# A change to a kernel

A Trainium2 kernel in Tile. Each change is traced through the code before it is run; then its result is given, and at the end why.

## The inputs

From the reference program:

~~~python
D_MODEL = 1024
BATCH = 1
SEQ = 2048
DEPTH = 1
N_HEADS = 16
HEAD_DIM = D_MODEL // N_HEADS
N_MIXERS = 2
CHUNK = 64
LEFT_CHUNKS = 8
BAND = (LEFT_CHUNKS + 1) * CHUNK
REL_CLIP = 128
N_REL = (CHUNK - 1) + REL_CLIP + 1
Q_BLOCK = 128
D_FF = int(math.ceil(D_MODEL * 8 / 3 / 256) * 256)
N_A_LAYERS = (DEPTH + N_MIXERS - 1) // N_MIXERS
RMS_EPS = 1e-6
kernel_name = "hybrid_chunkattn_stickbreak_trunk"
_drawn_inputs = setup_inputs
def setup_inputs(seed: int = 0) -> dict:
    key = jax.random.key(seed)
    ks = jax.random.split(key, 12)
    d, f = D_MODEL, D_FF
    nrm = lambda k, shape, fan: jax.random.normal(k, shape, jnp.float32) * (fan ** -0.5)
    gain = lambda k: 1.0 + 0.02 * jax.random.normal(k, (DEPTH, d), jnp.float32)
    return {
        "x": jax.random.normal(ks[0], (BATCH, SEQ, d), jnp.float32),
        "g_pre_mix": gain(ks[1]),
        "g_post_mix": gain(ks[2]),
        "w_qkv": nrm(ks[3], (DEPTH, d, 3 * d), d),
        "w_o": nrm(ks[4], (DEPTH, d, d), d),
        "rel_bias": 0.5 * jax.random.normal(ks[5], (N_A_LAYERS, N_HEADS, N_REL), jnp.float32),
        "g_pre_ffn": gain(ks[6]),
        "g_post_ffn": gain(ks[7]),
        "w_gate": nrm(ks[8], (DEPTH, d, f), d),
        "w_up": nrm(ks[9], (DEPTH, d, f), d),
        "w_down": nrm(ks[10], (DEPTH, f, d), f),
    }
def setup_inputs(seed=0):
    import zlib
    import numpy as np
    out = dict(_drawn_inputs(seed))
    spreads = {}
    factors = {'g_post_mix': 3.414, 'g_pre_ffn': 3.305, 'g_post_ffn': 4.957}
    for name, (base, spread) in spreads.items():
        noise = np.random.default_rng([zlib.crc32(name.encode()), seed]).standard_normal(out[name].shape)
        drawn = base * np.exp(spread * noise) if base else spread * noise
        out[name] = __import__('jax').numpy.asarray(drawn.astype(out[name].dtype))
    for name, factor in factors.items():
        out[name] = (out[name] * factor).astype(out[name].dtype)
    return out
~~~

## The kernel

This version passes the check below.

~~~python
from contextlib import ExitStack
import concourse.bass as bass
import concourse.tile as tile
from concourse import mybir
from concourse._compat import with_exitstack
from concourse.masks import make_identity
F32 = mybir.dt.float32
F32R = mybir.dt.float32r
AF = mybir.ActivationFunctionType
ALU = mybir.AluOpType
PSUM = bass.MemoryType.PSUM
DRAM = bass.MemoryType.DRAM
P = 128
D = 1024
SEQ = 2048
NH = 16
NPAIR = NH // 2
DFF = 2816
KT = D // P
HALF = 512
GROUP = 2 * HALF
NG = SEQ // GROUP
NF = DFF // P
LEFT = 4
N_REL = 192
EXT = 768
EPS = 1e-6
BIG = 1.0e38
C512 = 0.216
C256 = 0.110
QK_COST = 2 * KT * 3 * C512
V_COST = 4 * KT * 3 * C256
@with_exitstack
def trunk(
    ctx: ExitStack,
    tc: tile.TileContext,
    x: bass.AP,
    gains: bass.AP,
    w_a: bass.AP,
    w_o: bass.AP,
    rel_bias: bass.AP,
    w_gu: bass.AP,
    w_d: bass.AP,
    out: bass.AP,
):
    nc = tc.nc
    pe, act, dve, pool, sp = nc.tensor, nc.scalar, nc.vector, nc.gpsimd, nc.sync
    const = ctx.enter_context(tc.tile_pool(name="const", bufs=1))
    dram = ctx.enter_context(tc.tile_pool(name="dram", bufs=1, space=DRAM))
    wp = ctx.enter_context(tc.tile_pool(name="wp", bufs=2))
    hp = ctx.enter_context(tc.tile_pool(name="hp", bufs=2))
    xp = ctx.enter_context(tc.tile_pool(name="xp", bufs=2))
    ps = ctx.enter_context(tc.tile_pool(name="ps", bufs=2, space=PSUM))
    ident = const.tile([P, P], F32, name="ident")
    make_identity(nc, ident)
    neg_half = const.tile([P, 1], F32, name="neg_half")
    dve.memset(neg_half, -0.5)
    ones = const.tile([P, 1], F32, name="ones")
    dve.memset(ones, 1.0)
    gt = const.tile([P, 4, KT], F32, name="gt")
    sp.dma_start(gt, gains)
    PRE_MIX, POST_MIX, PRE_FFN, POST_FFN = range(4)
    x1_d = [dram.tile([P, KT, HALF], F32, name=f"x1_{i}") for i in range(2 * NG)]
    attn_d = [[dram.tile([P, HALF], F32, name=f"attn_{p}_{i}") for p in range(NPAIR)] for i in range(2 * NG)]
    khist_d = [[dram.tile([P, 2, HALF], F32, name=f"kh_{p}_{g}") for p in range(NPAIR)] for g in range(NG - 1)]
    vhist_d = [[dram.tile([P, 4, 256], F32, name=f"vh_{j}_{g}") for j in range(NPAIR // 2)] for g in range(NG - 1)]
    n_bounce = [0]
    ext_d = dram.tile([NH, EXT], F32, name="ext_d")
    with tc.tile_pool(name="extp", bufs=1) as extp:
        ext = extp.tile([NH, EXT], F32, name="ext")
        dve.memset(ext, 0.0)
        sp.dma_start(ext[:, 64 : 64 + N_REL], rel_bias)
        dve.tensor_copy(
            ext[:, 64 + N_REL :],
            ext[:, 63 + N_REL : 64 + N_REL].to_broadcast([NH, EXT - 64 - N_REL]),
        )
        sp.dma_start(ext_d, ext)
    plan = []
    for g in range(NG):
        plan += [w_a[n] for n in range(3 * NPAIR // 2)]
        plan += [w_o[c] for c in range(4)] * 2
    for g in range(NG):
        for c in range(NF // 2):
            plan += [w_gu[2 * c], w_gu[2 * c + 1], w_d[c]]
    ready = []
    def fetch():
        n = len(ready)
        if n == len(plan):
            return
        hi = wp.tile([P, 2048], F32R, tag="whi", name=f"whi_{n}")
        lo = wp.tile([P, 2048], F32R, tag="wlo", name=f"wlo_{n}")
        for c in range(2):
            s = slice(c * 1024, c * 1024 + 1024)
            raw = wp.tile([P, 1024], F32, tag="raw", name=f"raw_{n}_{c}", bufs=1)
            sp.dma_start(raw, plan[n][:, s])
            act.activation(hi[:, s], raw, AF.Copy)
            dve.tensor_tensor(lo[:, s], raw, hi[:, s].bitcast(F32), op=ALU.subtract)
        ready.append((hi, lo))
    taken = [0]
    def take(kk, ahead=True):
        n = taken[0]
        taken[0] += 1
        if len(ready) == n:
            fetch()
        if ahead:
            fetch()
        return tuple(w.rearrange("p (k c) -> p k c", k=kk) for w in ready[n])
    def products(pt, a_hi, a_lo, b_hi, b_lo, first, last):
        pe.matmul(pt, a_hi, b_hi, start=first, stop=False)
        pe.matmul(pt, a_hi, b_lo, start=False, stop=False)
        pe.matmul(pt, a_lo, b_hi, start=False, stop=last)
    def scratch(name):
        return xp.tile([P, 640], F32, tag="sc", name=name, bufs=4)
    def add_square(src, total, first, eng):
        if first:
            act.activation(total, src, AF.Square)
            return
        sq = scratch("sq")[:, :HALF]
        act.activation(sq, src, AF.Square)
        eng.tensor_tensor(total, total, sq, op=ALU.add)
    def rstd_rows(total, dst):
        pt = ps.tile([P, 4, P], F32, tag="mm", name="pssq")
        for b in range(4):
            pe.transpose(pt[:, b, :], total[:, b * P : b * P + P], ident)
        m = const.tile([P, 4], F32, tag="ms", name="ms", bufs=2)
        dve.reduce_sum(m, pt, axis=mybir.AxisListType.X)
        dve.tensor_scalar(m, m, 1.0 / D, EPS, op0=ALU.mult, op1=ALU.add)
        r = const.tile([P, 4], F32, tag="rs", name="rs", bufs=2)
        pool.tensor_tensor(r, m, neg_half.to_broadcast([P, 4]), op=ALU.pow)
        d = dram.tile([4, P], F32, name=f"rstd_{n_bounce[0]}")
        n_bounce[0] += 1
        sp.dma_start(d.rearrange("b t -> t b"), r)
        e = d[0:1, 0:1]
        sp.dma_start(dst, bass.AP(tensor=e.tensor, offset=e.offset, ap=[[0, P], [1, HALF]]))
    class Prep:
        def __init__(self, src, gain):
            self.src, self.gain = src, gain
        def load(self, eng=None):
            t = xp.tile([P, 10 * HALF], F32, tag="big", name="prep", bufs=1)
            self.t = t.rearrange("p (k c) -> p k c", k=10)
            for k in range(KT):
                sp.dma_start(self.t[:, k, :], self.src[:, k, :])
                add_square(self.t[:, k, :], self.t[:, 8, :], k == 0, eng or pool)
        def rstd(self):
            rstd_rows(self.t[:, 8, :], self.t[:, 9, :])
        def write(self, name):
            ht = hp.tile([P, 2, KT, HALF], F32R, tag="ht", name=name)
            for k in range(KT):
                h = self.t[:, k, :]
                dve.scalar_tensor_tensor(
                    h, h, gt[:, self.gain, k : k + 1], self.t[:, 9, :], op0=ALU.mult, op1=ALU.mult
                )
                act.activation(ht[:, 0, k, :], h, AF.Copy)
                dve.tensor_tensor(ht[:, 1, k, :], h, ht[:, 0, k, :].bitcast(F32), op=ALU.subtract)
            return ht
    class Post:
        def __init__(self, y, nrm, gain, res, dst):
            self.y, self.gain, self.res, self.dst = y, gain, res, dst
            self.total = nrm
        def square(self, dt, src, eng=None):
            add_square(src, self.total, dt == 0, eng or pool)
        def rstd(self):
            rstd_rows(self.total, self.total)
        def write(self, eng=None):
            for dt in range(KT):
                y = self.y[dt]
                io = xp.tile([P, HALF], F32, tag="io", name="res", bufs=3)
                sp.dma_start(io, self.res[:, dt, :])
                dve.scalar_tensor_tensor(
                    y, y, gt[:, self.gain, dt : dt + 1], self.total, op0=ALU.mult, op1=ALU.mult
                )
                (eng or pool).tensor_tensor(io, io, y, op=ALU.add)
                sp.dma_start(self.dst[:, dt, :], io)
    heads = (slice(0, 64), slice(64, 128))
    phase = {}
    hts = {}
    ats = {}
    qs, ks, vs, bias = {}, {}, {}, {}
    def bias_tile(h):
        t = phase["ap"].tile([P, 640], F32, tag="bias", name=f"bias{h}", bufs=3)
        e = ext_d[h : h + 1, 0:1]
        sp.dma_start(t, bass.AP(tensor=e.tensor, offset=e.offset, ap=[[1, P], [1, 640]]))
        pool.memset(t[0:64, 0:64], -BIG)
        pool.memset(t[64:128, 576:640], -BIG)
        return t
    def v_job(g, s, j, whi, wlo):
        ap, ht = phase["ap"], hts[s]
        if s == 0 and g > 0:
            v = ap.tile([P, 4, 256], F32, tag="v", name=f"vh_{g}_{j}", bufs=5)
            sp.dma_start(v, vhist_d[g - 1][j])
            vs[g, -1, j] = v
        v = ap.tile([P, 4, 256], F32, tag="v", name=f"v_{g}_{s}_{j}", bufs=5)
        for t2 in range(2):
            pt = ps.tile([P, 2, 256], F32, tag="mm", name="pv_")
            for u in range(2):
                c = slice((2 * t2 + u) * P, (2 * t2 + u) * P + P)
                for k in range(KT):
                    products(
                        pt[:, u, :], ht[:, 0, k, c], ht[:, 1, k, c], whi[:, k, :], wlo[:, k, :],
                        k == 0, k == KT - 1,
                    )
                    yield 3 * C256
            act.activation(v[:, 2 * t2 : 2 * t2 + 2, :], pt, AF.Copy)
        vs[g, s, j] = v
        if s == 1 and g + 1 < NG:
            sp.dma_start(vhist_d[g][j], v)
    def qk_job(g, s, p, whi, wlo, middle=None, end=None):
        ap, ht = phase["ap"], hts[s]
        q = ap.tile([P, 4, HALF], F32R, tag="q", name=f"q_{g}_{s}_{p}", bufs=2)
        here = slice((s + 1) * HALF, (s + 2) * HALF)
        a, b = heads
        for which in range(2):
            pt = ps.tile([P, HALF], F32, tag="mm", name="pqk")
            c = slice(which * P, which * P + P)
            for k in range(KT):
                products(
                    pt, whi[:, k, c], wlo[:, k, c], ht[:, 0, k, :], ht[:, 1, k, :], k == 0, k == KT - 1
                )
                yield 3 * C512
                if which == 0 and k == KT // 2 and middle:
                    middle()
            if which == 0:
                for h, own in enumerate(heads):
                    act.activation(q[a, h, :], pt[own, :], AF.Copy, scale=0.125)
                    dve.scalar_tensor_tensor(
                        q[a, 2 + h, :], pt[own, :], 0.125, q[a, h, :].bitcast(F32),
                        op0=ALU.mult, op1=ALU.subtract,
                    )
                    act.activation(q[b, h, :], pt[own, :], AF.Copy, scale=0.125)
            else:
                if end:
                    end()
                if s == 0:
                    kk = ap.tile([P, 2, 3 * HALF], F32R, tag="k", name=f"k_{g}_{p}", bufs=2)
                    ks[g, p] = kk
                    if g > 0:
                        sp.dma_start(kk[:, :, 0:HALF].bitcast(F32), khist_d[g - 1][p])
                kk = ks[g, p]
                for h, own in enumerate(heads):
                    act.activation(kk[a, h, here], pt[own, :], AF.Copy)
                    dve.tensor_tensor(
                        kk[b, h, here], pt[own, :], kk[a, h, here].bitcast(F32), op=ALU.subtract
                    )
        qs[g, s, p] = q
        if s == 1 and g + 1 < NG:
            sp.dma_start(khist_d[g][p], kk[:, :, here].bitcast(F32))
    class Attend:
        def __init__(self, g, s, p):
            self.g, self.s, self.p = g, s, p
            self.prev = (g, s) != (0, 0)
            self.sc = {}
            self.pT = None
        def blocks(self, ib):
            if not self.prev:
                return [(r, r) for r in range(ib + 1)]
            return [(r, 4 - ib + r if r <= ib else r - 1 - ib) for r in range(5)]
        def scores(self, ib):
            g, s, p = self.g, self.s, self.p
            ap = phase["ap"]
            if (g, p, "bias") not in bias:
                bias[g, p, "bias"] = [bias_tile(2 * p + h) for h in range(2)]
            q, kk = qs[g, s, p], ks[g, p]
            low, cols = heads[0], slice(ib * P, ib * P + P)
            if self.prev:
                n, k0 = 640, s * HALF + ib * P
                cuts = [(P, 512, 768), (768, 1024, 1408)]
            else:
                n, k0 = (ib + 1) * P, HALF
                cuts = [(0, n), (512, 512 + n)]
            st = phase["psa"].tile([P, 3 * HALF], F32, tag="S", name="st", bufs=1)
            for h in range(2):
                c0 = cuts[h][0]
                for a, b in zip(cuts[h][:-1], cuts[h][1:]):
                    key = slice(k0 + a - c0, k0 + b - c0)
                    pe.matmul(st[:, a:b], q[:, h, cols], kk[:, h, key], start=True, stop=False)
                    pe.matmul(st[:, a:b], q[low, 2 + h, cols], kk[low, h, key], start=False, stop=True)
            for h in range(2):
                c0 = cuts[h][0]
                sc = scratch("sc")
                nmax = ap.tile([P, 1], F32, tag="nmax", name="nmax", bufs=4)
                rows = ap.tile([P, 2], F32, tag="rows", name="rows", bufs=4)
                t = bias[g, p, "bias"][h]
                rev = t[:, n - 1 :: -1] if n == 640 else t[:, 0:n][:, ::-1]
                dve.tensor_tensor_reduce(
                    out=sc[:, :n], in0=st[:, c0 : c0 + n], in1=rev, scale=-1.0, scalar=3.0e38,
                    op0=ALU.add, op1=ALU.min, accum_out=nmax,
                )
                act.activation(
                    sc[:, :n], sc[:, :n], AF.Exp, bias=nmax, scale=-1.0, accum_out=rows[:, 0:1]
                )
                dve.reciprocal(rows[:, 1:2], rows[:, 0:1])
                pool.tensor_scalar(
                    sc[:, :n], sc[:, :n], rows[:, 1:2], 1.0, op0=ALU.mult, op1=ALU.mult
                )
                self.sc[ib, h] = sc
        def transposed(self, ib, fill):
            if self.pT is None:
                t = xp.tile([P, 10 * HALF], F32, tag="big", name="pT", bufs=1)
                self.pT = t.rearrange("p (h r q) -> p h r q", h=2, r=5)
            cols = slice(ib * P, ib * P + P)
            sc = [self.sc.pop((ib, h)) for h in range(2)]
            blocks = self.blocks(ib)
            for h in range(2):
                part = blocks[:4]
                tt = phase["psa"].tile([P, 4, P], F32, tag="tt", name="tt", bufs=2)
                for u, (r, b) in enumerate(part):
                    pe.transpose(tt[:, u, :], sc[h][:, b * P : b * P + P], ident)
                dst = self.pT[:, h, 0 : len(part), cols]
                if h == 0:
                    dve.tensor_copy(dst, tt[:, : len(part), :])
                else:
                    act.activation(dst, tt[:, : len(part), :], AF.Copy)
            fill()
            if self.prev:
                r, b = blocks[4]
                tt = phase["psa"].tile([P, 4, P], F32, tag="tt", name="tt", bufs=2)
                for h in range(2):
                    pe.transpose(tt[:, h, :], sc[h][:, b * P : b * P + P], ident)
                dve.tensor_copy(self.pT[:, :, 4, cols], tt[:, 0:2, :])
        def output(self):
            g, s, p = self.g, self.s, self.p
            j = p // 2
            cur = vs[g, s, j]
            before = (vs[g, 0, j] if s else vs.get((g, -1, j))) if self.prev else None
            terms = [(0, cur, 0, 0, HALF)]
            for r in range(1, 5 if self.prev else 4):
                if self.prev:
                    terms.append((r, before, r - 1, 0, r * P))
                if r < 4:
                    terms.append((r, cur, r, r * P, HALF))
            po = phase["psa"].tile([P, HALF], F32, tag="po", name="po", bufs=1)
            for n, (r, v, kb, c0, c1) in enumerate(terms):
                for h in range(2):
                    c = (p % 2) * P + h * 64
                    pe.matmul(
                        po[heads[h], c0:c1], v[:, kb, c : c + 64], self.pT[:, h, r, c0:c1],
                        start=n == 0, stop=n == len(terms) - 1,
                    )
            if p < NPAIR - 1:
                ot = xp.tile([P, HALF], F32, tag="io", name="ot", bufs=3)
                dve.tensor_copy(ot, po)
                sp.dma_start(attn_d[2 * g + s][p], ot)
            else:
                at = ats[g, s]
                act.activation(at[:, 0, p, :], po, AF.Copy)
                dve.tensor_tensor(at[:, 1, p, :], po, at[:, 0, p, :].bitcast(F32), op=ALU.subtract)
            said.add(("pv", g, s, p))
    def gather(g, s):
        at = hp.tile([P, 2, KT, HALF], F32R, tag="ht", name=f"at_{g}_{s}")
        for p in range(NPAIR - 1):
            a = xp.tile([P, HALF], F32, tag="io", name="al", bufs=3)
            sp.dma_start(a, attn_d[2 * g + s][p])
            act.activation(at[:, 0, p, :], a, AF.Copy)
            dve.tensor_tensor(at[:, 1, p, :], a, at[:, 0, p, :].bitcast(F32), op=ALU.subtract)
        ats[g, s] = at
    def o_half(g, s, at_step):
        while (g, s) not in ats:
            yield None
        at = ats[g, s]
        ap = phase["ap"]
        if s == 0:
            ys = [ap.tile([P, 2, HALF], F32, tag="v", name=f"y_{c}", bufs=5) for c in range(5)]
            y = [ys[n // 2][:, n % 2, :] for n in range(10)]
        else:
            ys = [
                ap.tile([P, 6 * HALF], F32, tag="k", name=f"y_{c}", bufs=2).rearrange("p (k c) -> p k c", k=6)
                for c in range(2)
            ]
            y = [ys[n // 6][:, n % 6, :] for n in range(10)]
        i = 2 * g + s
        post = Post(y[:KT], y[8], POST_MIX, x[i], x1_d[i])
        for dt in range(KT):
            if dt % 2 == 0:
                whi, wlo = take(KT)
            if dt in at_step:
                at_step[dt]()
            pt = ps.tile([P, HALF], F32, tag="mm", name="py")
            c = slice((dt % 2) * P, (dt % 2) * P + P)
            for k in range(KT):
                while k == KT - 1 and ("pv", g, s, NPAIR - 1) not in said:
                    yield None
                products(
                    pt, whi[:, k, c], wlo[:, k, c], at[:, 0, k, :], at[:, 1, k, :], k == 0, k == KT - 1
                )
                yield 3 * C512
            act.activation(y[dt], pt, AF.Copy)
            post.square(dt, pt)
        posts[g, s] = post
    def gate_up(f, s, whi, wlo, middle=None, end=None):
        pts = []
        for which in range(2):
            pt = ps.tile([P, HALF], F32, tag="mm", name="pgu")
            c = slice(which * P, which * P + P)
            for k in range(KT):
                products(
                    pt, whi[:, k, c], wlo[:, k, c], hts[s][:, 0, k, :], hts[s][:, 1, k, :],
                    k == 0, k == KT - 1,
                )
                yield 3 * C512
                if which == 0 and k == KT // 2 and middle:
                    middle()
            pts.append(pt)
        if end:
            end()
        fp = phase["fp"]
        if f % 2 == 0 and s == 0:
            phase["a_hi"] = fp.tile([P, 2, GROUP], F32R, tag="ahi", name=f"ahi_{f}", bufs=2)
            phase["a_lo"] = fp.tile([P, 2, GROUP], F32R, tag="alo", name=f"alo_{f}", bufs=2)
        a_hi, a_lo = phase["a_hi"], phase["a_lo"]
        a = scratch("a")[:, :HALF]
        act.activation(a, pts[0], AF.Silu)
        dve.tensor_tensor(a, a, pts[1], op=ALU.mult)
        cols = slice(s * HALF, s * HALF + HALF)
        act.activation(a_hi[:, f % 2, cols], a, AF.Copy)
        dve.tensor_tensor(a_lo[:, f % 2, cols], a, a_hi[:, f % 2, cols].bitcast(F32), op=ALU.subtract)
    def down(c, whi, wlo, accs, posts=None, at_step=None):
        a_hi, a_lo = phase["a_hi"], phase["a_lo"]
        for n in range(2 * KT):
            s, dt = (n // KT, n % KT) if posts else (n % 2, n // 2)
            if at_step and n in at_step:
                at_step[n]()
            cols = slice(s * HALF, s * HALF + HALF)
            d = slice(dt * P, dt * P + P)
            pt = phase["psf"].tile([P, HALF], F32, tag="pd", name="pd", bufs=6)
            for k in range(2):
                products(
                    pt, whi[:, k, d], wlo[:, k, d], a_hi[:, k, cols], a_lo[:, k, cols], k == 0, k == 1
                )
            yield 6 * C512
            acc = accs[dt][:, cols]
            if c == 0:
                dve.tensor_copy(acc, pt)
            else:
                dve.tensor_tensor(acc, pt, acc, op=ALU.add)
            if posts:
                posts[s].square(dt, acc, dve)
    def run(*steps):
        def go():
            for f in steps:
                f()
        return go
    def dense():
        preps = [Prep(x[s], PRE_MIX) for s in range(2)]
        preps[0].load(dve)
        fetch()
        preps[0].rstd()
        hts[0] = preps[0].write("h_0_0")
        preps[1].load(dve)
        def write(n, name):
            def go():
                hts[n] = preps[n].write(name)
            return go
        for g in range(NG):
            for p in range(NPAIR):
                qw = take(KT, ahead=p > 0)
                if p == 0:
                    vw = take(KT, ahead=False)
                    steps = (preps[1].rstd,), (write(1, f"h_{g}_1"),)
                    if g > 0:
                        last = posts[g - 1, 1]
                        steps = (last.rstd, preps[1].rstd), (last.write, write(1, f"h_{g}_1"))
                    yield from qk_job(g, 0, 0, *qw, middle=run(*steps[0]), end=run(*steps[1]))
                    said.add(("qk", g, 0, 0))
                    yield from v_job(g, 0, 0, *vw)
                    yield from qk_job(g, 1, 0, *qw)
                    said.add(("qk", g, 1, 0))
                    fetch()
                    yield from v_job(g, 1, 0, *vw)
                    continue
                for s in range(2):
                    yield from qk_job(g, s, p, *qw)
                    said.add(("qk", g, s, p))
                if p % 2 == 0:
                    vw = take(KT)
                    for s in range(2):
                        yield from v_job(g, s, p // 2, *vw)
            yield from o_half(g, 0, {})
            n = 2 * (g + 1)
            preps = (
                [Prep(x[n + s], PRE_MIX) for s in range(2)]
                if g + 1 < NG
                else [Prep(x1_d[s], PRE_FFN) for s in range(2)]
            )
            yield from o_half(
                g, 1,
                {
                    1: posts[g, 0].rstd, 2: posts[g, 0].write, 3: preps[0].load, 5: preps[0].rstd,
                    6: write(0, f"h_{g + 1}_0"), 7: preps[1].load,
                },
            )
        for g in range(NG):
            accs = None
            for c in range(NF // 2):
                last = c == NF // 2 - 1
                for f in (2 * c, 2 * c + 1):
                    w = take(KT)
                    hooks = [{}, {}]
                    if f == 0 and g == 0:
                        post = posts[NG - 1, 1]
                        hooks[0] = dict(
                            middle=run(post.rstd, preps[1].rstd),
                            end=run(post.write, write(1, "h2_0_1"), close_attention),
                        )
                    elif f == 0:
                        post = posts["f", g - 1, 1]
                        hooks[0] = dict(middle=post.rstd, end=run(post.write))
                    elif g + 1 < NG and f == NF - 2:
                        preps = [Prep(x1_d[2 * (g + 1) + s], PRE_FFN) for s in range(2)]
                        hooks[0] = dict(middle=preps[0].load)
                        hooks[1] = dict(end=preps[0].rstd)
                    elif g + 1 < NG and f == NF - 1:
                        hooks[0] = dict(end=write(0, f"h2_{g + 1}_0"))
                        hooks[1] = dict(end=preps[1].load)
                    for s in range(2):
                        yield from gate_up(f, s, *w, **hooks[s])
                if accs is None:
                    accs = [
                        phase["fp"].tile([P, GROUP], F32, tag=f"acc{dt}", name=f"acc_{g}_{dt}", bufs=1)
                        for dt in range(KT)
                    ]
                w = take(2)
                if not last:
                    yield from down(c, *w, accs)
                    continue
                mine = []
                for s in range(2):
                    nrm = phase["fp"].tile([P, HALF], F32, tag="nrm", name=f"nrm_{g}_{s}", bufs=2)
                    cols = slice(s * HALF, s * HALF + HALF)
                    mine.append(
                        Post(
                            [a[:, cols] for a in accs], nrm,
                            POST_FFN, x1_d[2 * g + s], out[2 * g + s],
                        )
                    )
                    posts["f", g, s] = mine[-1]
                steps = {10: mine[0].rstd, 12: mine[0].write}
                if g + 1 < NG:
                    steps[6] = preps[1].rstd
                    steps[8] = write(1, f"h2_{g + 1}_1")
                yield from down(c, *w, accs, mine, steps)
        end = posts["f", NG - 1, 1]
        end.rstd()
        end.write(dve)
    def open_ffn():
        phase["fp"] = stack_f.enter_context(tc.tile_pool(name="fp", bufs=2))
        phase["psf"] = stack_f.enter_context(tc.tile_pool(name="psf", bufs=2, space=PSUM))
    def close_attention():
        stack_a.close()
        open_ffn()
    said = set()
    posts = {}
    stack_a, stack_f = ExitStack(), ExitStack()
    ctx.enter_context(tc.manual_schedule(engines={mybir.EngineType.PE}))
    phase["ap"] = stack_a.enter_context(tc.tile_pool(name="ap", bufs=2))
    phase["psa"] = stack_a.enter_context(tc.tile_pool(name="psa", bufs=2, space=PSUM))
    work = dense()
    spent = [0.0]
    owed = [0.0]
    def fill(t):
        owed[0] += t
        while owed[0] > 0:
            c = next(work)
            if c is None:
                owed[0] = 0.0
                return
            spent[0] += c
            owed[0] -= c
    def until(key):
        while key not in said:
            c = next(work)
            assert c is not None, key
            spent[0] += c
            owed[0] -= c
    for g in range(NG):
        until(("qk", g, 0, 0))
        spent[0] = owed[0] = 0.0
        jobs = [Attend(g, i % 2, i // 2) for i in range(2 * NPAIR)]
        due, total = [], 0.0
        for p in range(NPAIR):
            seq = []
            if p == 0:
                seq = [("v", 0), ("qk", 1), ("v", 1)]
            else:
                seq = [("qk", 0), ("qk", 1)] + ([("v", 0), ("v", 1)] if p % 2 == 0 else [])
            for kind, s in seq:
                total += QK_COST if kind == "qk" else V_COST
                i = 2 * p + s
                due.append((4 * i - 1.4 if kind == "qk" else 4 * i + 4, total))
        slots = 8 * NPAIR
        for t in range(-1, slots):
            left = [(c - spent[0]) / max(d - t, 0.5) for d, c in due if c > spent[0]]
            rate = max(left + [3.8])
            if t + 1 < slots:
                job = jobs[(t + 1) // 4]
                until(("qk", g, job.s, job.p))
                job.scores((t + 1) % 4)
            fill(0.25 * rate)
            if t > 0 and t % 4 == 0:
                jobs[t // 4 - 1].output()
                i = t // 4 - 1
                fill(0.2 * rate)
            else:
                fill(0.2 * rate)
            if t >= 0:
                jobs[t // 4].transposed(t % 4, lambda: fill(0.15 * rate))
            fill(0.4 * rate)
            for s in range(2):
                if (g, s) not in ats and ("qk", g, s, NPAIR - 1) in said and ("pv", g, s, NPAIR - 2) in said:
                    gather(g, s)
        fill(2.0)
        jobs[-1].output()
    for c in work:
        pass
    stack_f.close()
_INS = ["x", "gains", "w_a", "w_o", "rel_bias", "w_gu", "w_d"]
def _layout(inputs):
    import numpy as np
    a = {k: np.asarray(v) for k, v in inputs.items()}
    def rows(w):
        return np.transpose(w.reshape(-1, P, w.shape[1]), (1, 0, 2))
    wqkv, wo, wg, wu, wd = (rows(a[n][0]) for n in ("w_qkv", "w_o", "w_gate", "w_up", "w_down"))
    slabs = []
    for p in range(NPAIR):
        slabs.append(
            np.concatenate([wqkv[:, :, P * p : P * p + P], wqkv[:, :, D + P * p : D + P * p + P]], axis=2)
        )
        if p % 2 == 0:
            c = 2 * D + P * p
            slabs.append(wqkv[:, :, c : c + 256])
    gu = [
        np.concatenate([wg[:, :, P * f : P * f + P], wu[:, :, P * f : P * f + P]], axis=2) for f in range(NF)
    ]
    gains = np.stack([a[n][0] for n in ("g_pre_mix", "g_post_mix", "g_pre_ffn", "g_post_ffn")])
    return {
        "x": np.transpose(a["x"].reshape(SEQ // HALF, HALF, KT, P), (0, 3, 2, 1)),
        "gains": np.transpose(gains.reshape(4, KT, P), (2, 0, 1)),
        "w_a": np.stack([s.reshape(P, 2048) for s in slabs]),
        "w_o": np.stack([wo[:, :, 256 * c : 256 * c + 256].reshape(P, 2048) for c in range(4)]),
        "rel_bias": a["rel_bias"].reshape(NH, N_REL),
        "w_gu": np.stack([s.reshape(P, 2048) for s in gu]),
        "w_d": np.stack([wd[:, 2 * c : 2 * c + 2, :].reshape(P, 2048) for c in range(NF // 2)]),
    }
def kernel(**inputs):
    import numpy as np
    import concourse.bacc as bacc
    from concourse.bass_utils import run_bass_kernel_spmd
    nc = bacc.Bacc("TRN2", target_bir_lowering=False, num_devices=1)
    arrays, args = {}, []
    laid = _layout(inputs)
    for name in _INS:
        v = np.ascontiguousarray(laid[name])
        arrays[f"in_{name}"] = v
        args.append(nc.dram_tensor(f"in_{name}", v.shape, mybir.dt.from_np(v.dtype), kind="ExternalInput").ap())
    out = nc.dram_tensor("out_dram", (SEQ // HALF, P, KT, HALF), F32, kind="ExternalOutput").ap()
    with tile.TileContext(nc) as tc:
        trunk(tc, *args, out)
    r = run_bass_kernel_spmd(nc, [arrays], core_ids=[0])
    y = r.results[0]["out_dram"]
    return np.ascontiguousarray(np.transpose(y, (0, 3, 2, 1))).reshape(1, SEQ, D)
~~~

## The check

Each version is built for the chip and then run in the instruction-level simulator with its race detector on. The run must end, and the outputs must be finite and agree with the reference within bounds. A version can fail by a data race, a semaphore race, a deadlock, NaN or inf, wrong values, a read of memory that it has not written, or a refusal by the build. The simulator fills memory that was never written with NaN and refuses most reads of bytes that still belong to an earlier tile. Tile gives a tile its slot at its first write; tiles of one tag take their slots in the order in which the code first writes them, while other ready work may be reordered; a deadlock over slots is found when the kernel is built. The race detector takes semaphore waits and drains, with what follows from them, as order. Queue order serves between TensorE's matmuls and transposes, except in the row-tile case below; on another engine it does not order a compute instruction's write after an earlier compute instruction's read, whatever the distance. It also counts as data races, when nothing orders them, two engines on one PSUM bank and 32-partition quadrant, reads included; two matmuls from different row tiles of one tiling mode into one bank and quadrant; and two Pool instructions in which different Q7 cores both read or both write the same 16 partitions, the cores being counted from each operand's start partition. A wait on an engine's compute instruction covers its earlier compute instructions. Most reads of SBUF or PSUM bytes last written under another tensor's name are refused, padding included.

## Change 1, to the kernel above

~~~diff
--- before.py
+++ after.py
@@ -55,7 +55,7 @@
     make_identity(nc, ident)
     neg_half = const.tile([P, 1], F32, name="neg_half")
     dve.memset(neg_half, -0.5)
-    ones = const.tile([P, 1], F32, name="ones")
+    ones = const.tile([P, P], F32, name="ones")
     dve.memset(ones, 1.0)
     gt = const.tile([P, 4, KT], F32, name="gt")
     sp.dma_start(gt, gains)
@@ -118,7 +118,7 @@
         sq = scratch("sq")[:, :HALF]
         act.activation(sq, src, AF.Square)
         eng.tensor_tensor(total, total, sq, op=ALU.add)
-    def rstd_rows(total, dst):
+    def rstd_rows(total, dst, near=False):
         pt = ps.tile([P, 4, P], F32, tag="mm", name="pssq")
         for b in range(4):
             pe.transpose(pt[:, b, :], total[:, b * P : b * P + P], ident)
@@ -127,6 +127,14 @@
         dve.tensor_scalar(m, m, 1.0 / D, EPS, op0=ALU.mult, op1=ALU.add)
         r = const.tile([P, 4], F32, tag="rs", name="rs", bufs=2)
         pool.tensor_tensor(r, m, neg_half.to_broadcast([P, 4]), op=ALU.pow)
+        if near:
+            diag = scratch("diag")[:, :HALF].rearrange("p (b t) -> p b t", b=4)
+            pt = ps.tile([P, 4, P], F32, tag="mm", name="prs")
+            for b in range(4):
+                dve.tensor_scalar(diag[:, b, :], ident, r[:, b : b + 1], 1.0, op0=ALU.mult, op1=ALU.mult)
+                pe.matmul(pt[:, b, :], ones, diag[:, b, :], start=True, stop=True)
+            act.activation(dst, pt.rearrange("p b t -> p (b t)"), AF.Copy)
+            return
         d = dram.tile([4, P], F32, name=f"rstd_{n_bounce[0]}")
         n_bounce[0] += 1
         sp.dma_start(d.rearrange("b t -> t b"), r)
@@ -141,29 +149,33 @@
             for k in range(KT):
                 sp.dma_start(self.t[:, k, :], self.src[:, k, :])
                 add_square(self.t[:, k, :], self.t[:, 8, :], k == 0, eng or pool)
-        def rstd(self):
-            rstd_rows(self.t[:, 8, :], self.t[:, 9, :])
-        def write(self, name):
-            ht = hp.tile([P, 2, KT, HALF], F32R, tag="ht", name=name)
+        def rstd(self, near=False):
+            rstd_rows(self.t[:, 8, :], self.t[:, 9, :], near)
+        def norm(self):
             for k in range(KT):
                 h = self.t[:, k, :]
                 dve.scalar_tensor_tensor(
                     h, h, gt[:, self.gain, k : k + 1], self.t[:, 9, :], op0=ALU.mult, op1=ALU.mult
                 )
+        def split(self, name):
+            ht = hp.tile([P, 2, KT, HALF], F32R, tag="ht", name=name)
+            for k in range(KT):
+                h = self.t[:, k, :]
                 act.activation(ht[:, 0, k, :], h, AF.Copy)
                 dve.tensor_tensor(ht[:, 1, k, :], h, ht[:, 0, k, :].bitcast(F32), op=ALU.subtract)
             return ht
     class Post:
-        def __init__(self, y, nrm, gain, res, dst):
+        def __init__(self, y, nrm, gain, res, dst, first=0):
+            self.first = first
             self.y, self.gain, self.res, self.dst = y, gain, res, dst
             self.total = nrm
         def square(self, dt, src, eng=None):
             add_square(src, self.total, dt == 0, eng or pool)
-        def rstd(self):
-            rstd_rows(self.total, self.total)
+        def rstd(self, near=False):
+            rstd_rows(self.total, self.total, near)
         def write(self, eng=None):
             for dt in range(KT):
-                y = self.y[dt]
+                y = self.y[self.first + dt]
                 io = xp.tile([P, HALF], F32, tag="io", name="res", bufs=3)
                 sp.dma_start(io, self.res[:, dt, :])
                 dve.scalar_tensor_tensor(
@@ -204,7 +216,9 @@
         vs[g, s, j] = v
         if s == 1 and g + 1 < NG:
             sp.dma_start(vhist_d[g][j], v)
-    def qk_job(g, s, p, whi, wlo, middle=None, end=None):
+    def qk_job(g, s, p, whi, wlo, start=None, middle=None, end=None):
+        if start:
+            start()
         ap, ht = phase["ap"], hts[s]
         q = ap.tile([P, 4, HALF], F32R, tag="q", name=f"q_{g}_{s}_{p}", bufs=2)
         here = slice((s + 1) * HALF, (s + 2) * HALF)
@@ -219,17 +233,16 @@
                 yield 3 * C512
                 if which == 0 and k == KT // 2 and middle:
                     middle()
+            if which == 1 and end:
+                end()
+            t = xp.tile([P, HALF], F32, tag="io", name="t", bufs=3)
+            act.activation(t, pt, AF.Copy, scale=(0.125, 1.0)[which])
             if which == 0:
                 for h, own in enumerate(heads):
-                    act.activation(q[a, h, :], pt[own, :], AF.Copy, scale=0.125)
-                    dve.scalar_tensor_tensor(
-                        q[a, 2 + h, :], pt[own, :], 0.125, q[a, h, :].bitcast(F32),
-                        op0=ALU.mult, op1=ALU.subtract,
-                    )
-                    act.activation(q[b, h, :], pt[own, :], AF.Copy, scale=0.125)
+                    act.activation(q[a, h, :], t[own, :], AF.Copy)
+                    dve.tensor_tensor(q[a, 2 + h, :], t[own, :], q[a, h, :].bitcast(F32), op=ALU.subtract)
+                    pool.tensor_scalar(q[b, h, :], t[own, :], 1.0, 1.0, op0=ALU.mult, op1=ALU.mult)
             else:
-                if end:
-                    end()
                 if s == 0:
                     kk = ap.tile([P, 2, 3 * HALF], F32R, tag="k", name=f"k_{g}_{p}", bufs=2)
                     ks[g, p] = kk
@@ -237,9 +250,9 @@
                         sp.dma_start(kk[:, :, 0:HALF].bitcast(F32), khist_d[g - 1][p])
                 kk = ks[g, p]
                 for h, own in enumerate(heads):
-                    act.activation(kk[a, h, here], pt[own, :], AF.Copy)
+                    act.activation(kk[a, h, here], t[own, :], AF.Copy)
                     dve.tensor_tensor(
-                        kk[b, h, here], pt[own, :], kk[a, h, here].bitcast(F32), op=ALU.subtract
+                        kk[b, h, here], t[own, :], kk[a, h, here].bitcast(F32), op=ALU.subtract
                     )
         qs[g, s, p] = q
         if s == 1 and g + 1 < NG:
@@ -358,21 +371,20 @@
             yield None
         at = ats[g, s]
         ap = phase["ap"]
-        if s == 0:
-            ys = [ap.tile([P, 2, HALF], F32, tag="v", name=f"y_{c}", bufs=5) for c in range(5)]
-            y = [ys[n // 2][:, n % 2, :] for n in range(10)]
-        else:
-            ys = [
-                ap.tile([P, 6 * HALF], F32, tag="k", name=f"y_{c}", bufs=2).rearrange("p (k c) -> p k c", k=6)
-                for c in range(2)
-            ]
-            y = [ys[n // 6][:, n % 6, :] for n in range(10)]
+        tag, per, bufs = (("k", 6, 2), ("v", 2, 5))[s]
+        y = []
+        def more():
+            t = ap.tile([P, per * HALF], F32, tag=tag, name=f"y_{len(y)}", bufs=bufs)
+            y.extend(t.rearrange("p (k c) -> p k c", k=per)[:, n, :] for n in range(per))
+        more()
         i = 2 * g + s
-        post = Post(y[:KT], y[8], POST_MIX, x[i], x1_d[i])
+        post = Post(y, y[0], POST_MIX, x[i], x1_d[i], 1)
         for dt in range(KT):
             if dt % 2 == 0:
                 whi, wlo = take(KT)
             if dt in at_step:
+                while ("pv", g, 1, NPAIR - 1) not in said:
+                    yield None
                 at_step[dt]()
             pt = ps.tile([P, HALF], F32, tag="mm", name="py")
             c = slice((dt % 2) * P, (dt % 2) * P + P)
@@ -383,10 +395,16 @@
                     pt, whi[:, k, c], wlo[:, k, c], at[:, 0, k, :], at[:, 1, k, :], k == 0, k == KT - 1
                 )
                 yield 3 * C512
-            act.activation(y[dt], pt, AF.Copy)
+            if len(y) == dt + 1:
+                while s == 0 and ("pv", g, 1, NPAIR - 1) not in said:
+                    yield None
+                more()
+            act.activation(y[dt + 1], pt, AF.Copy)
             post.square(dt, pt)
         posts[g, s] = post
-    def gate_up(f, s, whi, wlo, middle=None, end=None):
+    def gate_up(f, s, whi, wlo, start=None, middle=None, end=None):
+        if start:
+            start()
         pts = []
         for which in range(2):
             pt = ps.tile([P, HALF], F32, tag="mm", name="pgu")
@@ -416,7 +434,7 @@
     def down(c, whi, wlo, accs, posts=None, at_step=None):
         a_hi, a_lo = phase["a_hi"], phase["a_lo"]
         for n in range(2 * KT):
-            s, dt = (n // KT, n % KT) if posts else (n % 2, n // 2)
+            s, dt = n // KT, n % KT
             if at_step and n in at_step:
                 at_step[n]()
             cols = slice(s * HALF, s * HALF + HALF)
@@ -433,7 +451,7 @@
             else:
                 dve.tensor_tensor(acc, pt, acc, op=ALU.add)
             if posts:
-                posts[s].square(dt, acc, dve)
+                posts[s].square(dt, acc)
     def run(*steps):
         def go():
             for f in steps:
@@ -443,25 +461,28 @@
         preps = [Prep(x[s], PRE_MIX) for s in range(2)]
         preps[0].load(dve)
         fetch()
-        preps[0].rstd()
-        hts[0] = preps[0].write("h_0_0")
-        preps[1].load(dve)
-        def write(n, name):
+        preps[0].rstd(True)
+        preps[0].norm()
+        hts[0] = preps[0].split("h_0_0")
+        preps[1].load()
+        def split(n, name):
             def go():
-                hts[n] = preps[n].write(name)
+                hts[n] = preps[n].split(name)
             return go
         for g in range(NG):
             for p in range(NPAIR):
                 qw = take(KT, ahead=p > 0)
                 if p == 0:
                     vw = take(KT, ahead=False)
-                    steps = (preps[1].rstd,), (write(1, f"h_{g}_1"),)
-                    if g > 0:
+                    if g == 0:
+                        steps = dict(end=run(preps[1].rstd, preps[1].norm, split(1, "h_0_1")))
+                    else:
                         last = posts[g - 1, 1]
-                        steps = (last.rstd, preps[1].rstd), (last.write, write(1, f"h_{g}_1"))
-                    yield from qk_job(g, 0, 0, *qw, middle=run(*steps[0]), end=run(*steps[1]))
+                        steps = dict(start=split(1, f"h_{g}_1"), middle=last.rstd, end=last.write)
+                    yield from qk_job(g, 0, 0, *qw, **steps)
                     said.add(("qk", g, 0, 0))
                     yield from v_job(g, 0, 0, *vw)
+                    said.add(("v", g))
                     yield from qk_job(g, 1, 0, *qw)
                     said.add(("qk", g, 1, 0))
                     fetch()
@@ -474,43 +495,48 @@
                     vw = take(KT)
                     for s in range(2):
                         yield from v_job(g, s, p // 2, *vw)
-            yield from o_half(g, 0, {})
             n = 2 * (g + 1)
             preps = (
                 [Prep(x[n + s], PRE_MIX) for s in range(2)]
                 if g + 1 < NG
                 else [Prep(x1_d[s], PRE_FFN) for s in range(2)]
             )
+            yield from o_half(g, 0, {6: preps[0].load})
+            first = posts[g, 0]
             yield from o_half(
                 g, 1,
                 {
-                    1: posts[g, 0].rstd, 2: posts[g, 0].write, 3: preps[0].load, 5: preps[0].rstd,
-                    6: write(0, f"h_{g + 1}_0"), 7: preps[1].load,
+                    1: run(preps[0].rstd, first.rstd), 2: run(preps[0].norm, split(0, f"h_{g + 1}_0")),
+                    3: preps[1].load, 4: first.write, 6: preps[1].rstd, 7: preps[1].norm,
                 },
             )
         for g in range(NG):
+            end = g == NG - 1
             accs = None
             for c in range(NF // 2):
-                last = c == NF // 2 - 1
                 for f in (2 * c, 2 * c + 1):
+                    if end and f == NF - 1:
+                        break
                     w = take(KT)
                     hooks = [{}, {}]
                     if f == 0 and g == 0:
                         post = posts[NG - 1, 1]
                         hooks[0] = dict(
-                            middle=run(post.rstd, preps[1].rstd),
-                            end=run(post.write, write(1, "h2_0_1"), close_attention),
+                            start=split(1, "h2_0_1"), middle=post.rstd, end=run(post.write, close_attention)
                         )
                     elif f == 0:
-                        post = posts["f", g - 1, 1]
-                        hooks[0] = dict(middle=post.rstd, end=run(post.write))
-                    elif g + 1 < NG and f == NF - 2:
+                        pq = [posts["f", g - 1, s] for s in range(2)]
+                        hooks[0] = dict(start=split(1, f"h2_{g}_1"), middle=pq[1].rstd, end=pq[0].write)
+                        hooks[1] = dict(end=pq[1].write)
+                    elif not end and f == NF - 4:
                         preps = [Prep(x1_d[2 * (g + 1) + s], PRE_FFN) for s in range(2)]
-                        hooks[0] = dict(middle=preps[0].load)
-                        hooks[1] = dict(end=preps[0].rstd)
-                    elif g + 1 < NG and f == NF - 1:
-                        hooks[0] = dict(end=write(0, f"h2_{g + 1}_0"))
-                        hooks[1] = dict(end=preps[1].load)
+                        hooks[0] = dict(start=preps[0].load)
+                    elif not end and f == NF - 3:
+                        hooks[0] = dict(start=preps[0].rstd)
+                        hooks[1] = dict(start=preps[0].norm)
+                    elif not end and f == NF - 1:
+                        hooks[0] = dict(end=split(0, f"h2_{g + 1}_0"))
+                        hooks[1] = dict(middle=lambda: preps[1].load(dve))
                     for s in range(2):
                         yield from gate_up(f, s, *w, **hooks[s])
                 if accs is None:
@@ -518,29 +544,28 @@
                         phase["fp"].tile([P, GROUP], F32, tag=f"acc{dt}", name=f"acc_{g}_{dt}", bufs=1)
                         for dt in range(KT)
                     ]
-                w = take(2)
-                if not last:
-                    yield from down(c, *w, accs)
+                if c < NF // 2 - 1:
+                    yield from down(c, *take(2), accs)
                     continue
                 mine = []
                 for s in range(2):
                     nrm = phase["fp"].tile([P, HALF], F32, tag="nrm", name=f"nrm_{g}_{s}", bufs=2)
                     cols = slice(s * HALF, s * HALF + HALF)
                     mine.append(
-                        Post(
-                            [a[:, cols] for a in accs], nrm,
-                            POST_FFN, x1_d[2 * g + s], out[2 * g + s],
-                        )
+                        Post([t[:, cols] for t in accs], nrm, POST_FFN, x1_d[2 * g + s], out[2 * g + s])
                     )
                     posts["f", g, s] = mine[-1]
-                steps = {10: mine[0].rstd, 12: mine[0].write}
-                if g + 1 < NG:
-                    steps[6] = preps[1].rstd
-                    steps[8] = write(1, f"h2_{g + 1}_1")
-                yield from down(c, *w, accs, mine, steps)
-        end = posts["f", NG - 1, 1]
-        end.rstd()
-        end.write(dve)
+                if not end:
+                    steps = {4: preps[1].rstd, 8: preps[1].norm, 12: mine[0].rstd}
+                    yield from down(c, *take(2), accs, mine, steps)
+                    continue
+                w = take(KT)
+                wd = take(2)
+                yield from gate_up(f, 0, *w)
+                yield from gate_up(f, 1, *w)
+                yield from down(c, *wd, accs, mine, {10: mine[0].rstd, 11: mine[0].write})
+                mine[1].rstd(True)
+                mine[1].write(dve)
     def open_ffn():
         phase["fp"] = stack_f.enter_context(tc.tile_pool(name="fp", bufs=2))
         phase["psf"] = stack_f.enter_context(tc.tile_pool(name="psf", bufs=2, space=PSUM))
@@ -572,14 +597,14 @@
             spent[0] += c
             owed[0] -= c
     for g in range(NG):
-        until(("qk", g, 0, 0))
+        until(("v", g))
         spent[0] = owed[0] = 0.0
         jobs = [Attend(g, i % 2, i // 2) for i in range(2 * NPAIR)]
         due, total = [], 0.0
         for p in range(NPAIR):
             seq = []
             if p == 0:
-                seq = [("v", 0), ("qk", 1), ("v", 1)]
+                seq = [("qk", 1), ("v", 1)]
             else:
                 seq = [("qk", 0), ("qk", 1)] + ([("v", 0), ("v", 1)] if p % 2 == 0 else [])
             for kind, s in seq:
~~~

### Trace

1. Hunks in order.
- `ones` becomes [P, P].
- `rstd_rows` gains a `near` path: `diag` (tag sc), a second `mm` PSUM tile `prs`, one ACT copy.
- `Prep.write` splits into `norm` and `split`; `Post` gains `first`.
- `qk_job` gains `start`. A new SBUF tile `t` (tag io) takes the PSUM result, and q/k pieces are formed from `t`, one of them on Pool.
- `o_half`: s=0 takes tag k, s=1 takes tag v, allocated piece by piece with waits on `said`; y[0] is the total.
- `gate_up` gains `start`; `down` always uses n // KT, and the adds of its squares move to Pool.
- `dense`: hooks move; a last group is peeled.
- The driver waits for `("v", g)`, and `seq` loses ("v", 0).

2. Space. Bytes per partition:
- wp: 4096 + 2·8192 + 2·8192 = 36864.
- hp: 65536.
- xp: 10240 + 20480 + 6144 = 36864.
- ap: 16384 + 24576 + 20480 + 7680 + 256 = 69376.
- const, with 512 for `ones`: 512 + 32 + 512 + 128 + 64 + 64 = 1312.

The sum is 209952, against about 208 KiB. In the FFN phase fp is 32768 + 32768 + 4096 = 69632, which gives 210208. Both fit, with a margin of about 2.6 KB. PSUM: mm 2 + S 3 + tt 2 + po 1 = 8 banks; later mm 2 + pd 6 = 8.

3. The near path. `diag[:, b, :]` = ident · r[:, b], so `ones`.T @ diag puts r[t, b] on every partition at column b·128+t, matching the DMA broadcast it replaces. Four `start=True` matmuls share one bank on disjoint columns and none accumulates, so clearing bits does no harm. Two mm tiles are needed. At the initial call and at `mine[1].rstd(True)` no other mm tile is pending. `ones` is written by the memset and `ident` by `make_identity`. This part is sound.

4. Does y in `o_half(g, 0)` steal a live k slot? The first tile is written only after the k == 7 product, which waits for ("pv", g, 0, 7), the output at t=60. Job 13's scores on k_6 were issued by t=54, so k_6 is free. The tile gives y[0..5], for dt 0..4. At dt=5 `len(y) == 6`, and the loop `while s == 0 and ("pv", g, 1, NPAIR - 1) not in said` holds until job 15 has finished with k_7. For s=1 there are two entries per tile, so `more()` runs at dt=1, 3, 5, 7, five tiles in five v slots, after pv(g,1,7). `self.y[self.first + dt]` reads y[1..8]. No slot cycle is visible here.

5. Tag big (one slot). `6: preps[0].load` waits for pv(g,1,7), the last reader of pT. The order is then load 0, norm/split 0 at dt=2, load 1 at dt=3, norm at 7, split at the `start` of the next `qk_job`. Attention's next pT follows that. In the FFN, load 0 is at f=18, split 0 at the end of f=21 s=0, load 1 in the middle of s=1, split 1 at the next f=0. Each ht slot is reused after its last matmul. These hold.

6. Other buffers. Group 0's y tiles in tag v live until `last.write` at the end of qk_job(1,0,0), before v_job(1,0,0) writes tag v. Those in tag k end with `first.write` at dt=4. x1_d[1] is written in qk_job(1,0,0) before its load in o_half(1,1); x1_d[3] is written at f=0, before the load at f=18. `accs` of group 1 are first written in `down`, after both `pq` writes.

7. The driver. vs[g,0,0] exists once ("v", g) is said. Job 1's output at t=8 follows `until(("qk", g, 0, 1))` at t=7, which lies after v_job(g,1,0). Later v jobs: cumulative 73.0 µs is due at t=20, with a rate near 4 from t=-1, giving about 84. That closes with room. The last group takes gu20, gu21, wd10 in plan order, two slots live.

8. The new operands in `qk_job`. `act.activation(t, pt, AF.Copy, ...)` writes SBUF tile `t`, [128, 512]. Then, for h, own:
- `act.activation(q[a, h, :], t[own, :], AF.Copy)`: one input, shifted from 64 to 0 for h=1; no second input to compare.
- `dve.tensor_tensor(q[a, 2 + h, :], t[own, :], q[a, h, :].bitcast(F32), op=ALU.subtract)`.
- `pool.tensor_scalar(q[b, h, :], t[own, :], ...)`: SBUF only, so Pool may read it. `t` and `q` slots pass to other tiles only through Tile's release waits.

9. The subtract, by hand. h=0: own = 0:64; in0 starts at partition 0 of SBUF, in1 `q[a, 0]` at partition 0. Equal. h=1: own = 64:128; in0 `t[64:128]` starts at SBUF partition 64 and in1 `q[a, 1]` at partition 0. Two SBUF tensor inputs start in quadrants 2 and 0. In the old line in0 was `pt[own, :]`, in PSUM, so only one SBUF input existed and nothing had to match. The k branch repeats this: `t[own, :]` at 64 against `kk[a, h, here]` at 0.

10. Is that allowed? The Trainium skill's page "VectorE: DVE Perf Modes" states that the compiler back end compares the start partitions of the SBUF inputs of a `tensor_tensor` and refuses the instruction with NCC_IBIR297 when they differ. Tile's added waits for such an instruction address the hang with a later Vector instruction, not this refusal. No line moves the second half of `t` down to partition 0 before the subtract. The condition is met on the very first pair, at h=1, and depends on no schedule.

11. Could the remaining `tensor_tensor` lines be at fault too? In `split`, `gather`, `add_square` and `Post.write` both inputs start at partition 0. Only the q and k residuals break the rule.

12. Weighing. Slots, order, arithmetic and scheduling hold in the places traced. The certain fault is the pair of SBUF operands at partitions 64 and 0 in the h=1 subtracts of `qk_job`; it is static and would be met in the build, before any run. The remaining doubt is whether the build applied here includes that back-end comparison; with Tile's waits in place the values would be right. The forecast is a refusal by the build.

Verdict before the run: the build refuses it (chance of passing: 24 in 100).

### Result

The version passed the check.

## Why change 1 passed

A near version read memory that it had not written, or went out of bounds:

~~~text
RuntimeError: Attempt to read data for sbuf tensor y_1_4565 (id: 558) accessed memory that's potentially conflicting with
  - k_0_7_4352 (line 246, id: 523)
~~~

From that version to this one:

~~~diff
--- before.py
+++ after.py
@@ -166,5 +166,6 @@
             return ht
     class Post:
-        def __init__(self, y, nrm, gain, res, dst):
+        def __init__(self, y, nrm, gain, res, dst, first=0):
+            self.first = first
             self.y, self.gain, self.res, self.dst = y, gain, res, dst
             self.total = nrm
@@ -175,5 +176,5 @@
         def write(self, eng=None):
             for dt in range(KT):
-                y = self.y[dt]
+                y = self.y[self.first + dt]
                 io = xp.tile([P, HALF], F32, tag="io", name="res", bufs=3)
                 sp.dma_start(io, self.res[:, dt, :])
@@ -371,15 +372,12 @@
         at = ats[g, s]
         ap = phase["ap"]
-        if s == 1:
-            ys = [ap.tile([P, 2, HALF], F32, tag="v", name=f"y_{c}", bufs=5) for c in range(5)]
-            y = [ys[n // 2][:, n % 2, :] for n in range(9)]
-        else:
-            ys = [
-                ap.tile([P, 6 * HALF], F32, tag="k", name=f"y_{c}", bufs=2).rearrange("p (k c) -> p k c", k=6)
-                for c in range(2)
-            ]
-            y = [ys[n // 6][:, n % 6, :] for n in range(9)]
+        tag, per, bufs = (("k", 6, 2), ("v", 2, 5))[s]
+        y = []
+        def more():
+            t = ap.tile([P, per * HALF], F32, tag=tag, name=f"y_{len(y)}", bufs=bufs)
+            y.extend(t.rearrange("p (k c) -> p k c", k=per)[:, n, :] for n in range(per))
+        more()
         i = 2 * g + s
-        post = Post(y[1:], y[0], POST_MIX, x[i], x1_d[i])
+        post = Post(y, y[0], POST_MIX, x[i], x1_d[i], 1)
         for dt in range(KT):
             if dt % 2 == 0:
@@ -398,5 +396,9 @@
                 )
                 yield 3 * C512
-            act.activation(y[dt], pt, AF.Copy)
+            if len(y) == dt + 1:
+                while s == 0 and ("pv", g, 1, NPAIR - 1) not in said:
+                    yield None
+                more()
+            act.activation(y[dt + 1], pt, AF.Copy)
             post.square(dt, pt)
         posts[g, s] = post
~~~

The easiest place to break is the offset between where `o_half` stores each projection and where `Post.write` reads it. `y[0]` holds the sum of squares, so the eight results must be in `y[1]` to `y[8]`. The reader takes `y = self.y[self.first + dt]` with `first` = 1, and the writer is `act.activation(y[dt + 1], pt, AF.Copy)`, so every entry read was written.

The near version passed `y[1:]` to `Post`, so it also read `y[1]` to `y[8]`, but it stored with `act.activation(y[dt], pt, AF.Copy)`, reaching only `y[0]` to `y[7]`. `y[8]` was never written. For s = 0 two tag-`k` tiles hold six entries each, so `y[8]` is the third entry of the second tile, named `y_1`. Its columns 1024 to 1535 were last written as the first row of `here` for s = 1 in `k_0_7`. The message names that pair; picking `y[8]` within it follows from the code. The rule comes from the check: most reads of bytes last written under another tensor's name are refused. The same shift also put square sums over the dt = 0 result, so values would have been wrong too (not run).

Allocation by `more()` does not decide this: `len(y) == dt + 1` adds a tile just before `y[dt + 1]` is needed.

The trace in hindsight. Steps 10 and 12 went wrong. Step 9 read the operands correctly: `t[own, :]` starts at 64 and `q[a, h, :]` at 0 for h = 1, and the old input was in PSUM. Step 10 then assumed that the check's build includes the back-end comparison behind NCC_IBIR297. The result and the VectorE page disagree here: the page says the back end refuses such a `tensor_tensor`, and this version built and passed. The pass settles nothing about a chip. What was printed before the run is Tile's handling of exactly such an instruction: it makes the later Vector instructions that can hang wait. Step 10 mentioned this and set it aside, and step 12 kept only a small doubt.

Step 4 quoted the read, "reads y[1..8]", but never the write `act.activation(y[dt + 1], pt, AF.Copy)`, so the riskiest pairing was left half closed. Step 6 named the wrong trip for `x1_d[3]`: the load at f = 18 is of `x1_d[2]`, and `preps[1].load` reads `x1_d[3]` at f = 21, still after the write at f = 0. The space and schedule counts hold on recount.

To carry over. When a change moves an accumulator to the front of a list of tiles, list the indices written and the indices read for the first and last trip, and name the tile that any unwritten entry would reuse. Before forecasting a refusal from a compiler rule, look for evidence that the check's build applies it.
